# A change to a kernel

A Trainium2 kernel in raw Bass. Each change is traced through the code before it is run; then its result is given, and at the end why.

## The inputs

From the reference program:

~~~python
D_MODEL = 1024
BATCH = 1
SEQ = 1024
DEPTH = 1
DEC_BATCH = 8
DEC_SEQ = 8
PAST_LEN = 2048
PAGE_SIZE = 128
N_META = 16
N_HEADS = 16
HEAD_DIM = 64
N_KV_HEADS = 4
ATT_WIDTH = N_HEADS * HEAD_DIM
KV_WIDTH = N_KV_HEADS * HEAD_DIM
IDX_HEADS = 8
IDX_DIM = 64
TOPK_MAX = 256
Q_BLOCK = 128
GLA_HEADS = 4
GLA_DK = D_MODEL // 2 // GLA_HEADS
GLA_DV = D_MODEL // GLA_HEADS
GLA_KW = GLA_HEADS * GLA_DK
GLA_VW = GLA_HEADS * GLA_DV
GLA_GATE_RANK = 16
GLA_TAU = 16.0
GLA_CHUNK = 64
N_BRANCHES = 2
D_FF = 4 * D_MODEL
LN_EPS = 1e-5
DEEPNORM_ALPHA = (2 * DEPTH) ** 0.25
DEEPNORM_BETA = (8 * DEPTH) ** -0.25
IN_SIZES = (ATT_WIDTH, KV_WIDTH, KV_WIDTH, IDX_HEADS * IDX_DIM, IDX_DIM, IDX_HEADS,
            GLA_KW, GLA_KW, GLA_VW, GLA_VW, GLA_GATE_RANK, N_BRANCHES * D_MODEL)
IN_WIDTH = sum(IN_SIZES)
kernel_name = 'dsa_gla_gated_hybrid_step'
_drawn_inputs = setup_inputs
def setup_inputs(seed: int = 0) -> dict:
    key = jax.random.key(seed)
    ks = jax.random.split(key, 24)
    f32 = jnp.float32
    n_pages = PAST_LEN // PAGE_SIZE
    n_pool = (5 * DEC_BATCH * n_pages) // 4
    nrm = lambda kk, shape, scale=1.0: jax.random.normal(kk, shape, f32) * scale
    page_table = jax.random.permutation(ks[6], n_pool)[: DEC_BATCH * n_pages]
    page_table = page_table.reshape(DEC_BATCH, n_pages).astype(jnp.int32)
    return {
        'x_prompt': nrm(ks[0], (BATCH, SEQ, D_MODEL)),
        'x_sample': nrm(ks[1], (DEC_BATCH, DEC_SEQ, D_MODEL)),
        'cache_k': nrm(ks[2], (DEPTH, n_pool, PAGE_SIZE, N_KV_HEADS, HEAD_DIM)),
        'cache_v': nrm(ks[3], (DEPTH, n_pool, PAGE_SIZE, N_KV_HEADS, HEAD_DIM)),
        'cache_kidx': nrm(ks[4], (DEPTH, n_pool, PAGE_SIZE, IDX_DIM)),
        'state_gla': nrm(ks[5], (DEPTH, DEC_BATCH, GLA_HEADS, GLA_DK, GLA_DV)),
        'page_table': page_table,
        'meta_tokens': nrm(ks[7], (N_META, D_MODEL)),
        'ln_in_g': 1.0 + nrm(ks[8], (D_MODEL,), 0.02),
        'ln_in_b': nrm(ks[9], (D_MODEL,), 0.02),
        'w_in': nrm(ks[10], (DEPTH, D_MODEL, IN_WIDTH), D_MODEL ** -0.5),
        'w_gla_a2': nrm(ks[11], (DEPTH, GLA_GATE_RANK, GLA_KW), GLA_GATE_RANK ** -0.5),
        'b_gla_a': nrm(ks[12], (DEPTH, GLA_KW), 0.1),
        'gla_norm_g': 1.0 + nrm(ks[13], (DEPTH, GLA_DV), 0.02),
        'w_proj_attn': nrm(ks[14], (DEPTH, ATT_WIDTH, D_MODEL), ATT_WIDTH ** -0.5),
        'w_proj_gla': nrm(ks[15], (DEPTH, GLA_VW, D_MODEL), GLA_VW ** -0.5),
        'w_out': nrm(ks[16], (DEPTH, D_MODEL, D_MODEL), DEEPNORM_BETA * D_MODEL ** -0.5),
        'ln1_g': 1.0 + nrm(ks[17], (DEPTH, D_MODEL), 0.02),
        'ln1_b': nrm(ks[18], (DEPTH, D_MODEL), 0.02),
        'w_ff_up': nrm(ks[19], (DEPTH, D_MODEL, D_FF), D_MODEL ** -0.5),
        'w_ff_down': nrm(ks[20], (DEPTH, D_FF, D_MODEL), DEEPNORM_BETA * D_FF ** -0.5),
        'ln2_g': 1.0 + nrm(ks[21], (DEPTH, D_MODEL), 0.02),
        'ln2_b': nrm(ks[22], (DEPTH, D_MODEL), 0.02),
    }
def setup_inputs(seed=0):
    import zlib
    import numpy as np
    out = dict(_drawn_inputs(seed))
    spreads = {}
    factors = {'gla_norm_g': 24.468,
     'ln1_g': 2.737,
     'ln1_b': 2.785,
     'ln2_g': 7.604,
     'ln2_b': 7.785,
     'cache_k': 3.786,
     'cache_v': 2.982,
     'cache_kidx': 3.149}
    for name, (base, spread) in spreads.items():
        noise = np.random.default_rng([zlib.crc32(name.encode()), seed]).standard_normal(out[name].shape)
        drawn = base * np.exp(spread * noise) if base else spread * noise
        out[name] = jnp.asarray(drawn.astype(out[name].dtype))
    for name, factor in factors.items():
        out[name] = (out[name] * factor).astype(out[name].dtype)
    return out
~~~

## The kernel

This version passes the check below. Parts that the changes do not touch are left out, as marked.

~~~python
from contextlib import ExitStack
import numpy as np
import concourse.bass as bass
from concourse import mybir
F32 = mybir.dt.float32
F32R = mybir.dt.float32r
BF16 = mybir.dt.bfloat16
I32 = mybir.dt.int32
ALU = mybir.AluOpType
ACT = mybir.ActivationFunctionType
AX = mybir.AxisListType
P = 128
D = 1024
KC = D // P
SEQ, META, DB, DS = 1024, 16, 8, 8
TP = SEQ + META
TS = DB * DS
T = TP + TS
NT = -(-T // P)
N3 = T // 3
HD, NH, NKV, G = 64, 16, 4, 4
IH = 8
PAST, PAGE, NPG = 2048, 128, 16
NK = PAST + DS
TOPK = 256
GH, DK, DV, CH = 4, 128, 256, 64
RANK = 16
DFF = 4096
FB = DFF // 256
EPS = 1e-5
ALPHA = 2 ** 0.25
TAU = 16.0
NEG = -1e30
TAKEN = -3e38
UNIT = 2048
C_Q, C_K, C_V, C_QI, C_KI, C_GQ, C_GK, C_GV, C_OG, C_A1, C_GT = (
    0, 1024, 1280, 1536, 2048, 2120, 2632, 3144, 4168, 5192, 5208)
U_F1, U_Q, U_N, U_GATE, U_PA, U_PG, U_O, U_FF = 0, 4, 12, 21, 29, 33, 37, 41
N_UNITS = U_FF + 2 * FB
def is_natural(u):
    return U_N <= u < U_GATE or U_O <= u < U_FF
def is_filler(u):
    return U_Q <= u < U_PG
F_V = 6 * (U_N - U_Q)
F_N = F_V + NT
# ... lines 46 to 53 stand in the diff
    if hh < 0:
        return F_EARLY
    between = F_ATT - F_START - 2 * NH
    mid = min(max(hh + 1 - NH, 0), NH * (NT - 2))
    return F_START + min(hh + 1, NH) + between * mid // (NH * (NT - 2)) + max(hh + 1 - NH * (NT - 1), 0)
def fill_unit(f):
    if f < F_V:
        return U_Q + f // 6, f % 6, f % 6 == 5
    if f < F_GATE:
        return U_N + (f - F_V) // NT, (f - F_V) % NT, (f - F_V) % NT == NT - 1
    return U_GATE + (f - F_GATE) // 6, (f - F_GATE) % 6, (f - F_GATE) % 6 == 5
def fill_natural(f):
    return F_V <= f < F_GATE
def fill_to_sbuf(f):
    return F_V <= f < F_N
def fill_count(f):
    return sum(not fill_unit(j)[2] for j in range(f + 1))
def fill_stores(f):
    return sum(j % 3 == f % 3 and not fill_to_sbuf(j) for j in range(f))
def fill_unit_start(u):
    return next(f for f in range(N_FILL + 1) if f == N_FILL or fill_unit(f)[0] == u)
def fill_bank(f):
    if f < F_EARLY:
        return 7 if f % 2 == 0 else 3 if f < F_IDX else 6
    return 7
def idx_steps(g):
    i = 1 + g // IH
    return 0 if i < 2 else 1 if i < 5 else 2
def batches_of(i):
    return -(-(1 + (i + 1 if i < 8 else 0)) // 4)
def batches_before(hh, parity):
    return sum((batches_of(h // NH) + 1 - parity) // 2 for h in range(hh))
def halves_before(u):
# ... lines 87 to 104 left out
def build(nc, x_all, cache_k, cache_v, cache_kidx, state, page_table, ln_p, w_stream, w_a2, b_a,
# ... lines 106 to 108 left out
    with top:
# ... lines 110 to 116 left out
        def sem(name):
            return top.enter_context(nc.semaphore(name))
# ... lines 119 to 129 left out
        vs_d = dram("vs_d", (TS, NKV * HD))
        attT_d = dram("attT_d", (D, TP))
# ... lines 132 to 159 left out
        with ExitStack() as att:
# ... lines 161 to 163 left out
            with ExitStack() as b_st:
# ... lines 165 to 185 left out
                vnat = alloc(b_st, "vnat", [P, NT, NKV * HD])
# ... lines 187 to 191 left out
            kS, pP, ptb, oT, diag0 = region(
                ("kS", [P, NKV, 1056], F32R), ("pP", [P, 2, 1044]), ("ptb", [P, 2, 9 * P]), ("oT", [P, 2, P]),
# ... lines 194 to 201 left out
            ax = [kT3[:, 3, 0:TP], kT3[:, 2, 0:TP], axk[:, 0:TP], axq[:, 0, 0:TP]]
        gq, gk, kd, zz, bb, a1T, reset, gv, gvs, s0, sx, kem, qdm, at, ken, wa2, ba, dec, bd64, ostg, gst = region(
            ("gq", [P, T]), ("gk", [P, T]), ("kd", [P, T]), ("zz", [P, T]), ("bb", [P, T]),
            ("a1T", [RANK, T]), ("reset", [P, T], BF16), ("gv", [P, NT, DV]), ("gvs", [TS, DV]),
            ("s0", [P, DB, DV]), ("sx", [P, 4, DV]), ("kem", [TS, DB, DK]), ("qdm", [P, 576]),
            ("at", [P, 2, CH]), ("ken", [P, 2, DK]), ("wa2", [RANK, 512]), ("ba", [P, GH]),
            ("dec", [P, 25]), ("bd64", [TS, CH]), ("ostg", [P, 2, DV]), ("gst", [P, 2, T]))
        oin, ogin, gnb = region(("oin", [P, 4, D]), ("ogin", [P, 4, D]), ("gnb", [P, DV]))
        gst2, pst2, m_hi, m_lo = region(("gst2", [P, 2, T]), ("pst2", [P, 2, T]), ("m_hi", [P, KC, T], F32R),
                                        ("m_lo", [P, KC, T], F32R))
        lg1, lb1 = region(("lg1", [P, D]), ("lb1", [P, D]))
        a_hi, lg2, lb2 = region(("a_hi", [P, 2, 2, T], F32R), ("lg2", [P, D]), ("lb2", [P, D]))
        kraw = isc[:, mask_at(7):mask_at(7) + TP]
        knat = [isc[:, mask_at(6) + 384 * s:mask_at(6) + 384 * s + 384] for s in range(2)]
        raw_in = [sem("raw_in0"), sem("raw_in1")]
        w_split = sem("w_split")
        half_done, unit_done = sem("half_done"), sem("unit_done")
        evac = sem("evac")
        stage = sem("stage")
        consts = sem("consts")
        ln_in = sem("ln_in")
        x_in = [sem(f"x_in{i}") for i in range(5)]
        n_var, n_std, n_shift, n_z, n_g, n_h = (
            sem(n) for n in ("n_var", "n_std", "n_shift", "n_z", "n_g", "n_h"))
        h_out = sem("h_out")
        tr_ok, hi_ok, lo_ok = sem("tr_ok"), sem("hi_ok"), sem("lo_ok")
        st_out = [sem("st_out0"), sem("st_out1")]
        fill_mm, fill_ev = sem("fill_mm"), sem("fill_ev")
        fst_out = [sem(f"fst_out{i}") for i in range(3)]
        att_out = [sem("att_out0"), sem("att_out1")]
        al_in = [sem(f"al_in{i}") for i in range(4)]
        g_sig = sem("g_sig")
        kn_tr, kn_ok = sem("kn_tr"), sem("kn_ok")
        kn_out = [sem("kn_out0"), sem("kn_out1")]
        ks_in, ks_hi, ks_ok = sem("ks_in"), sem("ks_hi"), sem("ks_ok")
        q_in = [sem("q_in0"), sem("q_in1")]
        q_hi_ok, q_lo_ok = sem("q_hi_ok"), sem("q_lo_ok")
        ix_mm, ix_relu, ix_acc = sem("ix_mm"), sem("ix_relu"), sem("ix_acc")
        sx_in, wb_ok = sem("sx_in"), sem("wb_ok")
        kx_in = [sem("kx_in0"), sem("kx_in1")]
# ... lines 242 to 248 stand in the diff
        qk_ok, mx_ok, exp_ok = sem("qk_ok"), sem("mx_ok"), sem("exp_ok")
        def fill_at(f):
            return kT3[:, 3 if f < F_EARLY else 2, N3 * (f % 3):N3 * (f % 3) + N3]
        def probs_t(hh, c, n=1):
            if hh % 3 < 2:
                return ptb[:, hh % 3, P * c:P * c + P * n]
            return kT3[:, 3, P * c:P * c + P * n] if c < 8 else ptx[:, :]
        pt_tr, pt_a, pt_v, pv_ok, o_ev, p_ok = (
            sem(n) for n in ("pt_tr", "pt_a", "pt_v", "pv_ok", "o_ev", "p_ok"))
        d_set, d_cst = sem("d_set"), sem("d_cst")
        kg_in = [sem(f"kg_in{i}") for i in range(3)]
        vg_in = [sem(f"vg_in{i}") for i in range(4)]
        vn_in = [sem("vn_in0"), sem("vn_in1")]
        kt_tr, kt_a, kt_v, kt_qk = sem("kt_tr"), sem("kt_a"), sem("kt_v"), sem("kt_qk")
        d_qk, d_mx, d_exp, d_p, d_ptr, d_pa, d_pv, d_o, d_oev = (
            sem(n) for n in ("d_qk", "d_mx", "d_exp", "d_p", "d_ptr", "d_pa", "d_pv", "d_o", "d_oev"))
        d_oc, d_ot = sem("d_oc"), sem("d_ot")
        g_in = [sem("g_in0"), sem("g_in1")]
        s_done = sem("s_done")
        ga_set, ga_in, ga_z, ga_step, ga_e, ga_ready = (
            sem(n) for n in ("ga_set", "ga_in", "ga_z", "ga_step", "ga_e", "ga_ready"))
        ga_lg, ga_at, ga_am, ga_kn, ga_u, ga_s, ga_o, ga_oe, ga_head = (
            sem(n) for n in ("ga_lg", "ga_at", "ga_am", "ga_kn", "ga_u", "ga_s", "ga_o", "ga_oe", "ga_head"))
        ga_so, ga_q = sem("ga_so"), sem("ga_q")
        pa_mm, pa_ev, pa_out = sem("pa_mm"), sem("pa_ev"), sem("pa_out")
        ga_oo = [sem("ga_oo0"), sem("ga_oo1")]
        po_in = [sem(f"po_in{i}") for i in range(4)]
        po_set, po_v, po_sd, po_sl, po_ok, po_tr, po_hi, po_lo = (
            sem(n) for n in ("po_set", "po_v", "po_sd", "po_sl", "po_ok", "po_tr", "po_hi", "po_lo"))
        mg_hi, mg_lo, l_own = sem("mg_hi"), sem("mg_lo"), sem("l_own")
        l_tr, l_hi, l_lo = sem("l_tr"), sem("l_hi"), sem("l_lo")
        ln2_in = sem("ln2_in")
        f_relu, f_hi, f_lo, f_half, f_add = (
            sem(n) for n in ("f_relu", "f_hi", "f_lo", "f_half", "f_add"))
        def barrier(eng, n):
            eng.drain().then_inc(stage, 1)
            eng.wait_ge(stage, 4 * n)
        OT = [(i, P * i, P) for i in range(8)] + [(8, SEQ, META), (9, TP, TS)]
# ... lines 287 to 292 left out
        def _(pool):
# ... lines 294 to 301 left out
                (tri16[:, :], ALU.is_ge, NEG, [[-1, META]], 1),
                (causal[0:CH, :], ALU.is_ge, 0.0, [[1, CH]], -1),
                (causal[CH:P, :], ALU.is_ge, 0.0, [[1, CH]], -1),
                (d8[:, :, :], ALU.not_equal, 1.0, [[-DS, DB], [-1, DS]], 1)]
            for n, (tile, compare, fill, pattern, mult) in enumerate(selects):
                if n:
                    pool.wait_ge(consts, n)
                pool.affine_select(out=tile, in_=tile, compare_op=compare, fill=fill, base=0,
                                   pattern=pattern, channel_multiplier=mult).then_inc(consts, 1)
            pool.wait_ge(consts, 7)
            def split(s, landed, used):
                pool.wait_ge(raw_in[s], landed)
                if used is not None:
                    pool.wait_ge(unit_done, used)
                pool.tensor_tensor(pool_go[:, 0:1], pool_go[:, 1:2], pool_go[:, 1:2], ALU.mult)
                pool.tensor_copy(w_hi[:, s, :], raw[:, s, :])
                pool.drain()
                for c in range(4):
                    part = slice(512 * c, 512 * c + 512)
                    last = pool.tensor_tensor(w_lo[:, s, part], raw[:, s, part], w_hi[:, s, part].bitcast(F32),
                                              ALU.subtract)
                last.then_inc(w_split, 1)
            def shift(n0, x, b, tiles):
                for t in tiles:
                    r = rows_of(t)
                    pool.wait_ge(n_g, n0 + t + 1)
                    pool.tensor_tensor(x[:r, t, :], x[:r, t, :], b[:r, :], ALU.add).then_inc(n_h, 1)
            def split_units(u0, u1):
                with pool.Fori(u0 // 2, u1 // 2) as i:
                    for s in range(2):
                        split(s, 16 * i + 16, 2 * i + s - 1)
            shift(0, h_sb, lb, range(4))
            split(0, 16, None)
# ... lines 335 to 341 stand in the diff
                gather_keys(pool, kpg[gg % 3], cache_k, gg // 4, gg % 4, kg_in[gg % 3])
            def gather_v(b):
                for grp in range(4):
                    if b:
                        pool.wait_ge(s_done, 4 * (b - 1) + grp + 1)
                    gather_keys(pool, vpg[:, grp, :, :], cache_v, b, grp, vg_in[grp])
            pool.wait_ge(wb_ok, 1)
            pool.wait_ge(pv_ok, NH * 16)
            pool.wait_ge(mx_ok, NH * 8)
            gather_k(0)
            gather_k(1)
            pool.wait_ge(stage, 12)
            for gg in range(2, 5):
                gather_k(gg)
            gather_v(0)
            for b in range(DB):
                for gg in range(4 * b + 5, min(4 * b + 7, 4 * DB)):
                    gather_k(gg)
                if b in (2, 5):
                    u = U_PA - 1 + (b - 2) // 3
                    split(u % 2, 16 * (u // 2) + 16, u - 1)
                for gg in range(4 * b + 7, min(4 * b + 9, 4 * DB)):
                    gather_k(gg)
                if b + 1 < DB:
                    gather_v(b + 1)
            split_units(U_PA + 1, U_FF - 1)
            split((U_FF - 1) % 2, 16 * ((U_FF - 1) // 2) + 16, U_FF - 2)
            pool.wait_ge(ln2_in, 32)
            def scaled(t):
                r = rows_of(t)
                pool.wait_ge(n_z, NT + t + 1)
                pool.tensor_tensor(res[:r, t, :], res[:r, t, :], lg1[:r, :], ALU.mult)
                pool.drain()
# ... lines 375 to 377 left out
            split(U_FF % 2, 16 * (U_FF // 2) + 16, U_FF - 1)
            for t in L_POOL[5:]:
                scaled(t)
            pool.wait_ge(w_split, U_FF + 1)
            pool.wait_ge(n_h, NT + len(L_POOL))
            def low(a, c, his):
                pool.wait_ge(f_hi, his)
                pool.tensor_tensor(a_lo[:, a, c, :], rl[:, c, :], a_hi[:, a, c, :].bitcast(F32),
                                   ALU.subtract).then_inc(f_lo, 1)
            split(0, 16 * ((U_FF + 1) // 2) + 16, U_FF)
            low(0, 0, 1)
            split(1, 16 * ((U_FF + 2) // 2) + 16, U_FF + 1)
            low(0, 1, 2)
            low(1, 0, 3)
            split(0, 16 * ((U_FF + 3) // 2) + 16, U_FF + 2)
            low(1, 1, 4)
            with pool.Fori(0, (FB - 2) // 2) as i:
                for o in range(2):
                    u = U_FF + 4 + 2 * o
                    split(1, 32 * i + (16 * (u // 2) + 16), 4 * i + (u - 1))
                    low(o, 0, 4 * i + (5 + 2 * o))
                    split(0, 32 * i + (16 * ((u + 1) // 2) + 16), 4 * i + u)
                    low(o, 1, 4 * i + (6 + 2 * o))
            pool.wait_ge(w_split, N_UNITS)
            shift(NT, res, lb2, range(NT))
        @block.sync
        def _(sp):
            def load_unit(u, s, landed_before=None):
                if landed_before is not None:
                    sp.wait_ge(w_split, landed_before)
# ... lines 408 to 410 left out
            def load_units(u0, u1):
                for u in range(u0, u1):
                    load_unit(u, u % 2, u - 1 if u >= 2 else None)
# ... lines 414 to 421 left out
            load_units(0, 1)
            load_x(5, 8, 3)
            sp.dma_start(h_sb[0:80, 8, :], x_all[SEQ:T, :]).then_inc(x_in[4], 16)
            load_units(1, 2)
# ... lines 426 to 434 left out
            load_units(2, 4)
            barrier(sp, 1)
            def dup_keys(dst, src_rows, done):
                for half in range(2):
                    d = dst[HD * half:HD * half + HD, :]
                    sp.dma_start(d[:, 0:META], src_rows[:, SEQ:TP]).then_inc(done, 16)
                    sp.dma_start(d[:, META:TP], src_rows[:, 0:SEQ]).then_inc(done, 16)
# ... lines 442 to 444 left out
            sp.dma_start(wi_d, kT3[HD:HD + IH, 2, TP:T]).then_inc(misc_out, 16)
# ... lines 446 to 457 left out
            def load_sample(h):
                for b in range(2):
                    sp.dma_start(qiS2[HD * b:HD * b + HD, :, HD * b + DS * h:HD * b + DS * h + DS],
                                 qiT_d[HD * h:HD * h + HD, TP:T].rearrange(
# ... lines 462 to 476 left out
                    sp.dma_start(ki_p[at0:at0 + P, :], src[:, 256:320]).then_inc(s, 16)
                else:
                    sp.dma_start(k_p[0:META, :], src[0:META, 0:256]).then_inc(s, 16)
                    sp.dma_start(ki_p[0:META, :], src[0:META, 256:320]).then_inc(s, 16)
                    sp.dma_start(k_s, src[META:80, 0:256]).then_inc(s, 16)
                    sp.dma_start(ki_s, src[META:80, 256:320]).then_inc(s, 16)
            load_unit(6, 0, 5)
            sp.wait_ge(misc_out, 32)
            for b in range(2):
                sp.dma_start(knew[HD * b:HD * b + HD, :, :], kT3[0:HD, 2, TP:T].rearrange(
                    "d (r b t) -> d r b t", b=2, t=DS)[:, :, b, :]).then_inc(sx_in, 16)
            for i in range(3, 8):
                sp.wait_ge(q_lo_ok, i - 2)
                load_qi(i)
                if i == 4:
                    load_unit(7, 1, 6)
                if i < 7:
                    load_sample(2 * (i - 3))
                    load_sample(2 * (i - 3) + 1)
                    load_kx(i - 3)
            sp.wait_ge(kn_out[0], 32 * 4 + 64)
            sp.wait_ge(kn_out[1], 32 * 4)
            sp.wait_ge(ix_acc, 7 * IH)
            for q in range(4, 16):
                if q >= 8:
                    sp.wait_ge(kx_tr, q - 7)
                load_kx(q)
                if q in (7, 10, 13):
                    load_unit(8 + (q - 7) // 3, q % 2 == 0, 7 + (q - 7) // 3)
            load_units(11, 15)
            sp.wait_ge(fill_ev, F_N)
            sp.dma_start(v_p[META:TP, :].rearrange("(t p) c -> p t c", p=P), vnat[:, 0:8, :]).then_inc(misc_out, 16)
            sp.dma_start(v_p[0:META, :], vnat[0:META, 8, :]).then_inc(misc_out, 16)
# ... lines 510 to 521 stand in the diff
                r = P if i < 8 else META
                sp.wait_ge(o_ev, p + 1)
                sp.dma_start(attT_d[P * k:P * k + P, P * i:P * i + r], oT[:, p % 2, 0:r]).then_inc(att_out[p % 2], 16)
            for i in range(NT):
                r = rows_of(i)
                for n in range(NKV):
                    j = NKV * i + n
                    if j >= 2:
                        sp.wait_ge(cq_lo, j - 1)
                    for half in range(2):
                        sp.dma_start(qraw2[HD * half:HD * half + HD, j % 2, :, :r],
                                     q_v[:, G * n:G * n + G, P * i:P * i + r]).then_inc(cq_in[j % 2], 16)
                    if j >= 4:
                        store_pair(2 * (j - 4))
                        store_pair(2 * (j - 4) + 1)
                    while u < U_PA + 1 and fill_unit_start(u - 3) < fills_by(4 * (j - 2)):
                        load_unit(u, u % 2, u - 1)
                        u += 1
            sp.wait_ge(pv_ok, NH * 16)
            sp.wait_ge(mx_ok, NH * 8)
            for j in range(2):
                for n2 in range(2):
                    at0 = 512 * j + 256 * n2
                    sp.dma_start(qs[HD * n2:HD * n2 + HD, j, :, :],
                                 qT_d[at0:at0 + 256, TP:T].rearrange("(g d) t -> d g t", d=HD)).then_inc(d_cst, 16)
            for p in range(2 * (NKV * NT - 4), NH * NT // 2):
                store_pair(p)
            load_units(u, U_PA + 1)
            for half in range(2):
                sp.wait_ge(att_out[half], 16 * (NH * NT // 4))
            barrier(sp, 3)
            def load_att(c):
                if c >= 4:
                    sp.wait_ge(lo_ok, NT + c - 3)
                sp.dma_start(ax[c % 4], attT_d[P * c:P * c + P, :]).then_inc(al_in[c % 4], 16)
            load_att(0)
            for b in range(DB):
# ... lines 559 to 561 left out
                if b in (3, 6):
                    load_units(U_PA + b // 3, U_PA + b // 3 + 1)
# ... lines 564 to 569 left out
            load_units(U_PA + 3, U_PA + 4)
            barrier(sp, 4)
            def load_gates(dst, first, src2, dst2, base):
                for m in range(KC):
# ... lines 574 to 577 left out
                    if m % 2 == 1:
                        load_units(base + 4 + m // 2, base + 5 + m // 2)
# ... lines 580 to 587 left out
            for h in range(GH):
# ... lines 589 to 595 left out
                sp.dma_start(gv[0:META, 8, :], cols[SEQ:TP, :]).then_inc(ga_in, 16)
                sp.dma_start(gvs[:, :], cols[TP:T, :]).then_inc(ga_in, 16)
# ... lines 598 to 618 left out
            barrier(sp, 5)
# ... lines 620 to 625 left out
            barrier(sp, 6)
# ... lines 627 to 634 left out
            load_units(41, 45)
# ... lines 636 to 649 left out
        def _(pe):
            def unit_f(s, ready, free):
                pe.wait_ge(w_split, ready)
# ... lines 653 to 676 left out
            def unit_n(s, ready, free, t0):
                pe.wait_ge(w_split, ready)
# ... lines 679 to 693 left out
            barrier(pe, 1)
# ... lines 695 to 706 left out
            def fill(f, k0=0, k1=KC):
# ... lines 708 to 710 left out
                if k0 == 0:
                    if m == 0:
                        pe.wait_ge(w_split, u + 1)
                    if f >= F_EARLY:
# ... lines 715 to 797 left out
            for f in range(F_IDX + 38, F_EARLY):
                fill(f)
            barrier(pe, 2)
            def qk(hh):
# ... lines 802 to 810 left out
                for p in range(np_):
                    out, keys = ps[:r, bank + p, 0:w], kS[:, n, w * p:w * p + w]
# ... lines 813 to 817 left out
            def tr(hh, j):
# ... lines 819 to 825 left out
                for m, (at0, wid) in enumerate(chunks_of(i)[4 * j:4 * j + 4]):
                    slot = P * (m + j // 2)
                    last = pe.transpose(ps[:wid, 4 + j % 2, slot:slot + r], pP[:r, hh % 2, at0:at0 + wid], ident[:r, :r])
# ... lines 829 to 852 left out
            for f in range(F_EARLY, F_START):
                fill(f)
            pe.wait_ge(c_ks_ok, NKV)
            f = F_START
# ... lines 857 to 872 left out
            barrier(pe, 3)
# ... lines 874 to 888 left out
            for b in range(DB):
# ... lines 890 to 910 left out
                scores(4, lambda j: kT3[:, j, TP + DS * b:TP + DS * b + DS], DS, maskS[:, PAST:NK]).then_inc(d_qk, 1)
# ... lines 912 to 931 left out
                def av(j):
# ... lines 933 to 936 left out
                    for m in range(4 if j < 4 else 1):
                        for n in range(NKV):
# ... lines 939 to 951 left out
            barrier(pe, 4)
            def project(h, q):
                s = (U_PA + h) % 2
                if q == 0:
                    pe.wait_ge(w_split, U_PA + h + 1)
# ... lines 957 to 1049 left out
            barrier(pe, 5)
# ... lines 1051 to 1056 left out
            barrier(pe, 6)
# ... lines 1058 to 1060 left out
            pe.wait_ge(w_split, U_O + 1)
# ... lines 1062 to 1070 left out
            def normed(t):
                if t in L_OWN:
                    pe.wait_ge(l_own, L_OWN.index(t) + 1)
                else:
                    pe.wait_ge(n_h, NT + L_POOL.index(t) + 1)
# ... lines 1076 to 1080 left out
            for q, (u, t) in enumerate(BOTH):
                if t == 0:
                    pe.wait_ge(w_split, u + 1)
# ... lines 1084 to 1101 left out
            pe.wait_ge(w_split, U_FF + 1)
# ... lines 1103 to 1114 left out
            def up(s, ready, free):
                pe.wait_ge(w_split, ready)
# ... lines 1117 to 1129 left out
            def down(s, a, ready, hidden, adds):
                pe.wait_ge(w_split, ready)
# ... lines 1132 to 1155 left out
        def _(act):
# ... lines 1157 to 1161 left out
            def norm(which, x, transposed=None, ok=None, lag=4):
                n0 = NT * which
                for t in range(NT + (lag if ok else 1)):
# ... lines 1165 to 1174 left out
                    if ok and t >= lag:
# ... lines 1176 to 1179 left out
                        act.activation(xt_hi[:, :, P * u:P * u + r], src[:, :, :r], ACT.Copy).then_inc(ok, 1)
            norm(0, h_sb, tr_ok, hi_ok)
            barrier(act, 1)
            for e in range(8):
# ... lines 1184 to 1188 left out
                act.activation(dst.rearrange("p (n m) -> p n m", m=N3), ps[:, 3 * c:3 * c + 3, 0:N3], ACT.Copy).then_inc(evac, 1)
# ... lines 1190 to 1192 left out
            act.activation(kiS[:, 0:TP], kraw, ACT.Copy).then_inc(ks_hi, 1)
            def qi_hi(i):
# ... lines 1195 to 1197 left out
                act.activation(qhi[:, :, :], qraw[:, i % 2, :, :], ACT.Copy).then_inc(q_hi_ok, 1)
            def fill_out(f):
                u, m, last_one = fill_unit(f)
                if last_one:
                    act.wait_ge(unit_done, u + 1)
                else:
                    act.wait_ge(fill_mm, fill_count(f))
                src = ps[:, fill_bank(f), :]
                if fill_to_sbuf(f):
                    r = rows_of(m)
                    act.activation(vnat[:r, m, :], src[:r, 0:256], ACT.Copy).then_inc(fill_ev, 1)
                    return
                done = fst_out[f % 3]
                if fill_stores(f):
                    act.wait_ge(done, 16 * fill_stores(f))
                if fill_natural(f):
                    r, wid = rows_of(m), 256
                    col = 256 * (u - U_N - 1)
                    dst = gvog_d[P * m:P * m + r, col:col + 256]
                else:
                    r, wid = P, N3
                    into, row = (qT_d, 2 * (u - U_Q)) if u < U_N else (gate_d, 2 * (u - U_GATE))
                    row = P * (row + m // 3)
                    dst = into[row:row + P, N3 * (m % 3):N3 * (m % 3) + N3]
                act.activation(fill_at(f)[:r, 0:wid], src[:r, 0:wid], ACT.Copy).then_inc(fill_ev, 1)
                act.wait_ge(fill_ev, f + 1)
                act.dma_start(dst, fill_at(f)[:r, 0:wid]).then_inc(done, 16)
# ... lines 1225 to 1227 left out
            for i in range(1, 8):
                _, w, np_ = keys_of(i)
                for h in range(IH):
# ... lines 1231 to 1233 left out
                    act.wait_ge(ix_mm, g + 1)
                    if g >= 2:
                        act.wait_ge(ix_acc, g - 1)
                    act.activation(relu[:, g % 2, 0:w * np_].rearrange("p (n m) -> p n m", m=w),
                                   ps[:, 4 * (g % 2):4 * (g % 2) + np_, 0:w], ACT.Relu,
                                   scale=HD ** -0.5).then_inc(ix_relu, 1)
                    for f in range(step // KC, (step + idx_steps(g)) // KC):
                        fill_out(f)
                    step += idx_steps(g)
            act.wait_ge(ix_acc, 7 * IH)
            def pages_ev(q):
                act.wait_ge(kx_tr, q + 1)
                if q >= 2:
                    act.wait_ge(s_mm, q - 1)
                act.activation(kxT[:, q % 2, :], ps[:, q % 2, :], ACT.Copy).then_inc(kx_ev, 1)
            def sample_relu(q):
                w = 512 if q < 16 else 4 * DS
                act.wait_ge(s_mm, q + 1)
                if q >= 2:
                    act.wait_ge(i_mm, q - 1)
                act.activation(relu2[:, q % 2, 0:w], ps[:, 2 + q % 2, 0:w], ACT.Relu, scale=HD ** -0.5).then_inc(s_relu, 1)
            def sample_out(p):
                w = 512 if p < 4 else DS
                act.wait_ge(i_mm, min(4 * p + 4, 17))
                act.activation(iscS[:, 512 * p:512 * p + w], ps[0:TS, 4 + p % 2, 0:w], ACT.Copy).then_inc(i_ev, 1)
            for t in range(19):
                if t < 16:
                    pages_ev(t)
                if 1 <= t < 18:
                    sample_relu(t - 1)
                if t >= 2 and (t - 2) % 4 == 3 or t == 18:
                    sample_out((t - 2) // 4)
                for f in (F_IDX + 2 * t, F_IDX + 2 * t + 1):
# ... lines 1267 to 1282 stand in the diff
                if j >= 2:
                    act.wait_ge(qk_ok, G * (j - 1))
                act.activation(qh2[:, j % 2, :, :r], qraw2[:, j % 2, :, :r], ACT.Copy).then_inc(cq_hi, 1)
            def exp(hh):
                i = hh // NH
                r = rows_of(i)
                _, w, np_ = keys_of(i)
                act.wait_ge(mx_ok, hh + 1)
                part = pP[:r, hh % 2, 0:w * np_]
# ... lines 1292 to 1299 stand in the diff
            for hh in range(NH * NT):
                i = hh // NH
                if batches_of(i) > 1:
                    size = min(4, i + 2 - 4)
                    act.wait_ge(pt_tr, tr_before(hh) + 2)
                    act.activation(probs_t(hh, 4, size), ps[:, 5, 0:P * size], ACT.Copy).then_inc(pt_a, 1)
                if hh + 2 < NH * NT:
                    exp(hh + 2)
                if f < fills_by(hh):
                    fill_out(f)
                    f += 1
                if hh % G == G - 2 and (hh + 2) // G + 1 < NKV * NT:
                    q_split((hh + 2) // G + 1)
            barrier(act, 3)
            def att_hi(c):
                act.wait_ge(al_in[c % 4], 16 * (c // 4 + 1))
                act.activation(xt_hi[:, c, 0:TP], ax[c % 4], ACT.Copy).then_inc(hi_ok, 1)
            def kt_upper(gg):
                act.wait_ge(kt_tr, gg + 1)
                if gg >= 2:
                    act.wait_ge(kt_qk, gg - 1)
                act.activation(kt[:, gg % 2, 1, :], ps[:, 6, :], ACT.Copy).then_inc(kt_a, 1)
            kt_upper(0)
            kt_upper(1)
            for b in range(DB):
                kt_upper(4 * b + 2)
                kt_upper(4 * b + 3)
                if b == DB - 1:
                    att_hi(0)
                    att_hi(1)
                act.wait_ge(d_mx, b + 1)
                if b:
                    act.wait_ge(d_ptr, 5 * b)
                act.activation(pS[:, :], flat[:, 0:NK], ACT.Exp, bias=mx[:, 1:2], scale=HD ** -0.5,
# ... lines 1334 to 1337 left out
                if b + 1 < DB:
                    fill_out(F_ATT + 2 * b)
                    kt_upper(4 * b + 5)
                    fill_out(F_ATT + 2 * b + 1)
                for j in (1, 3):
# ... lines 1343 to 1347 left out
                    act.activation(ptS[:, 1, :], ps[:, 6, :], ACT.Copy).then_inc(d_pa, 1)
# ... lines 1349 to 1355 left out
            act.activation(xt_hi[:, :, TP:T], attT[:, :, :], ACT.Copy).then_inc(hi_ok, 1)
            barrier(act, 4)
# ... lines 1358 to 1363 left out
            for h in range(GH):
# ... lines 1365 to 1378 left out
                for n in range(11):
                    if n < 10:
# ... lines 1381 to 1386 left out
                        act.activation(ken[:r, e % 2, :], ps[:r, 2 + e % 2, 0:DK], ACT.Copy).then_inc(ga_kn, 1)
                    if n:
# ... lines 1389 to 1394 left out
                        act.activation(ostg[:r, e % 2, :], ps[:r, 6, 0:DV], ACT.Copy).then_inc(ga_oe, 1)
# ... lines 1396 to 1398 left out
            barrier(act, 5)
            act.wait_ge(po_v, 1)
            act.activation(ssq[:, :, :], ssq[:, :, :], ACT.Sqrt).then_inc(po_sd, 1)
            for n in range(12):
# ... lines 1403 to 1406 left out
                if n >= 2:
# ... lines 1408 to 1410 left out
                    act.activation(xt_hi[:, :, at0:at0 + r], src[:, :, :r], ACT.Copy).then_inc(po_hi, 1)
            barrier(act, 6)
            for m in range(KC + 2):
                if m >= 2:
                    act.wait_ge(evac, evacs_before(U_PG) + m - 1)
                    act.activation(m_hi[:, m - 2, :], gst2[:, m % 2, :], ACT.Copy).then_inc(mg_hi, 1)
                if m < KC:
                    sigmoid(gst2, m, 32, 64)
            for t in range(NT + 3):
                if t >= 3:
# ... lines 1421 to 1424 left out
                    act.activation(m_hi[:, :, P * u:P * u + r], src[:, :, :r], ACT.Copy).then_inc(l_hi, 1)
# ... lines 1426 to 1432 left out
            def hidden(a, halves, units, lows, used):
                for c in range(2):
# ... lines 1435 to 1444 left out
                    act.activation(a_hi[:, a, c, :], rl[:, c, :], ACT.Copy).then_inc(f_hi, 1)
# ... lines 1446 to 1454 left out
        def _(dve):
# ... lines 1456 to 1486 left out
            def lo_part(cols, slot, ok, x_hi=xt_hi, x_lo=xt_lo):
                n = cols.stop - cols.start
                src = flat[:, 1024 * slot:1024 * slot + 1024].rearrange("p (k n) -> p k n", n=P)
                dve.tensor_tensor(x_lo[:, :, cols], src[:, :, :n], x_hi[:, :, cols].bitcast(F32),
                                  ALU.subtract).then_inc(ok, 1)
# ... lines 1492 to 1512 left out
            barrier(dve, 1)
            dve.memset(kiS[:, TP:1056].bitcast(F32), 0.0)
# ... lines 1515 to 1531 left out
            lower = slice(HD, P)
            dve.tensor_tensor(kiS[lower, 0:TP], kraw[lower, :], kiS[lower, 0:TP].bitcast(F32),
                              ALU.subtract).then_inc(ks_ok, 1)
# ... lines 1535 to 1541 left out
            def qi_lo(i):
                dve.wait_ge(q_hi_ok, i)
                dve.tensor_tensor(qlo[:, :, :], qraw[:, i % 2, :, :], qhi[:, :, :].bitcast(F32),
                                  ALU.subtract).then_inc(q_lo_ok, 1)
# ... lines 1546 to 1595 left out
                    dve.scalar_tensor_tensor(at, lm, 1 << b, at, ALU.bitwise_and, ALU.bitwise_or)
                    dve.drain()
                dve.tensor_tensor(tk, at, sg, ALU.bitwise_xor)
                dve.drain()
            def select(which):
                c = slice(which[0], which[-1] + 1)
                counts(which, ALU.is_gt)
                dve.tensor_scalar(need[:, c], cnt[:, c], -1.0, float(TOPK), ALU.mult, ALU.add)
                dve.drain()
                for j in which:
                    x, m, r, n = sets[j]
                    eq = eqb[:r, 0:n]
                    dve.tensor_scalar(eq, x, take[:r, j:j + 1].bitcast(F32), None, ALU.is_equal)
                    dve.drain()
                    dve.tensor_tensor_scan(x, eq, eq, 0.0, ALU.add, ALU.max)
                    dve.drain()
                    dve.scalar_tensor_tensor(eq, x, need[:r, j:j + 1], eq, ALU.is_le, ALU.mult)
                    dve.drain()
                    if r == P:
                        dve.tensor_tensor(m, m, eq, ALU.add)
                        dve.drain()
                        dve.tensor_scalar(m, m, 1.0, -NEG, ALU.subtract, ALU.mult)
                    else:
                        dve.tensor_tensor(eq, m, eq, ALU.add)
                        dve.drain()
                        dve.tensor_scalar(m[:, 0:PAST].rearrange("s (g m p) -> s p g m", g=4, m=4),
                                          eq[:, 0:PAST].rearrange("s (p g m) -> s p g m", g=4, m=4),
                                          1.0, -NEG, ALU.subtract, ALU.mult)
                        dve.tensor_scalar(m[:, PAST:NK], eq[:, PAST:NK], 1.0, -NEG, ALU.subtract, ALU.mult)
                    dve.drain()
                    last, add = (m[:, n - P:n], tri[:, :]) if r == P else (m[:, PAST:NK], triS[:, :])
                    dve.tensor_tensor(last, last, add, ALU.add)
            dve.memset(cnt[:, :], 0.0)
# ... lines 1629 to 1634 stand in the diff
            select(range(7, 8))
            dve.memset(masks[:, 0:META], 0.0)
# ... lines 1637 to 1647 stand in the diff
            dve.memset(vnat[HD:P, 8, :], 0.0)
            dve.drain()
            def q_split(j):
                r = rows_of(j // NKV)
                dve.wait_ge(cq_hi, j + 1)
                dve.tensor_tensor(ql2[:, j % 2, :, :r], qraw2[:, j % 2, :, :r], qh2[:, j % 2, :, :r].bitcast(F32),
                                  ALU.subtract).then_inc(cq_lo, 1)
            def masked_max(hh):
                i = hh // NH
                r = rows_of(i)
                _, w, np_ = keys_of(i)
                bank = 0 if np_ == 3 else 2 * (hh % 2)
                mask = masks[:r, mask_at(i):mask_at(i) + w * np_] if i < 8 else tri16[:r, :]
                dve.wait_ge(qk_ok, hh + 1)
                if hh >= 2:
                    dve.wait_ge(pt_tr, tr_before(hh - 1))
                v = lambda a: a.rearrange("p (n m) -> p n m", m=w)
                dve.tensor_tensor_reduce(out=v(pP[:r, hh % 2, 0:w * np_]), in0=ps[:r, bank:bank + np_, 0:w],
                                         in1=v(mask), scale=-HD ** -0.5, scalar=3e38, op0=ALU.add, op1=ALU.min,
                                         accum_out=mx[:r, hh % 2:hh % 2 + 1]).then_inc(mx_ok, 1)
            def evac_p(hh, j):
                i = hh // NH
                dve.wait_ge(pt_tr, tr_before(hh) + j + 1)
                if j:
                    dve.tensor_copy(probs_t(hh, 8), ps[:, 4, P:2 * P]).then_inc(pt_v, 1)
                elif i < 8:
                    size = min(4, i + 2)
                    dve.tensor_copy(probs_t(hh, 0, size), ps[:, 4, 0:P * size]).then_inc(pt_v, 1)
                else:
                    dve.tensor_copy(probs_t(hh, 0)[:, 0:META], ps[:, 4, 0:META]).then_inc(pt_v, 1)
            def reciprocals(p):
                i, m = p // 8, 2 * p % NH
                r = rows_of(i)
# ... lines 1681 to 1700 left out
            for hh in range(NH * NT):
# ... lines 1702 to 1710 left out
                if hh % G == G - 1 and (hh + 1) // G + 1 < NKV * NT:
                    q_split((hh + 1) // G + 1)
            o_out(NH * NT // 2 - 1)
            barrier(dve, 3)
            def att_lo(c):
                dve.wait_ge(hi_ok, NT + c + 1)
                dve.tensor_tensor(xt_lo[:, c, 0:TP], ax[c % 4], xt_hi[:, c, 0:TP].bitcast(F32),
                                  ALU.subtract).then_inc(lo_ok, 1)
# ... lines 1719 to 1778 left out
            dve.tensor_tensor(xt_lo[:, :, TP:T], attT[:, :, :], xt_hi[:, :, TP:T].bitcast(F32), ALU.subtract)
            barrier(dve, 4)
# ... lines 1781 to 1791 left out
            def pa_gated(h, q):
                dve.wait_ge(unit_done if q == 5 else pa_mm, U_PA + h + 1 if q == 5 else 5 * h + q + 1)
# ... lines 1794 to 1801 left out
            dve.memset(reset[:, TP:T].rearrange("p (c n) -> p c n", n=DS)[:, :, 0:1], 0.0)
# ... lines 1803 to 1805 left out
            segs = [(0, SEQ, CH), (SEQ, TP, META), (TP, T, DS)]
            for h in range(GH):
# ... lines 1808 to 1812 left out
                dve.scalar_tensor_tensor(zz[:, :], zz[:, :], 0.0, kd[:, :], ALU.min, ALU.subtract)
# ... lines 1814 to 1828 left out
                for a, z, n in segs:
                    v = bb[:, a:z].rearrange("p (c n) -> p c n", n=n)
                    dve.tensor_tensor(zz[:, a:z].rearrange("p (c n) -> p c n", n=n),
                                      v[:, :, n - 1:n].broadcast_to((P, (z - a) // n, n)), v, ALU.subtract)
# ... lines 1833 to 1836 left out
                dve.tensor_copy(qdm[:, :].rearrange("p (b c) -> p b c", c=72)[:, :, 0:DS],
                                gq[:, TP:T].rearrange("p (b t) -> p b t", t=DS))
# ... lines 1839 to 1884 left out
            barrier(dve, 5)
# ... lines 1886 to 1905 left out
            barrier(dve, 6)
            for m in range(KC):
                gated(m, U_PG, gst2, pst2, KC)
                dve.wait_ge(mg_hi, m + 1)
                dve.tensor_tensor(m_lo[:, m, :], gst2[:, m % 2, :], m_hi[:, m, :].bitcast(F32), ALU.subtract).then_inc(mg_lo, 1)
# ... lines 1911 to 2008 left out
def kernel(**inputs):
# ... lines 2010 to 2014 left out
    arrays = {
        "x_all": f(np.concatenate([inp["x_prompt"][0], inp["meta_tokens"], inp["x_sample"].reshape(TS, D)])),
        "cache_k": f(inp["cache_k"][0].reshape(pool, PAGE, NKV * HD)),
        "cache_v": f(inp["cache_v"][0].reshape(pool, PAGE, NKV * HD)),
# ... lines 2019 to 2028 left out
    outs = [("y_p", (SEQ, D)), ("y_s", (TS, D)), ("k_p", (TP, 256)), ("v_p", (TP, 256)), ("ki_p", (TP, HD)),
# ... lines 2030 to 2036 left out
    return (r["y_p"].reshape(1, SEQ, D), r["y_s"].reshape(DB, DS, D),
            r["k_p"].reshape(1, 1, TP, NKV, HD), r["v_p"].reshape(1, 1, TP, NKV, HD), r["ki_p"].reshape(1, 1, TP, HD),
            r["st_p"].reshape(1, 1, GH, DK, DV), r["k_s"].reshape(1, DB, DS, NKV, HD),
            r["v_s"].reshape(1, DB, DS, NKV, HD), r["ki_s"].reshape(1, DB, DS, HD),
            r["st_s"].reshape(1, DB, GH, DK, DV))
~~~

## The check

Each version is built for the chip and then run in the instruction-level simulator with its race detector on. The run must end, and the outputs must be finite and agree with the reference within bounds. A version can fail by a data race, a semaphore race, a deadlock, NaN or inf, wrong values, a read of memory that it has not written, or a refusal by the build. The simulator fills memory that was never written with NaN and refuses most reads of bytes that still belong to an earlier tile.

## Change 1, to the kernel above

~~~diff
--- before.py
+++ after.py
@@ -46,8 +46,9 @@
 F_GATE = F_V + NT * (U_GATE - U_N)
 N_FILL = F_GATE + 6 * (U_PA - U_GATE)
 F_IDX = 9
-F_EARLY = F_V + 7 * NT
-F_START = F_EARLY + 6
+F_EARLY = F_V + 8 * NT
+F_START = F_EARLY + 2
+F_KEYS = [F_V + 5 * NT + 3 * n for n in range(NKV)]
 F_DEC = 2 * (DB - 1)
 F_ATT = N_FILL - F_DEC
 def fills_by(hh):
@@ -242,7 +243,7 @@
         kx_tr, kx_ev, s_mm, s_relu, i_mm, i_ev = (
             sem(n) for n in ("kx_tr", "kx_ev", "s_mm", "s_relu", "i_mm", "i_ev"))
         misc_out = sem("misc_out")
-        c_ks_hi, c_ks_ok = sem("c_ks_hi"), sem("c_ks_ok")
+        c_ks_free, c_ks_hi, c_ks_ok = sem("c_ks_free"), sem("c_ks_hi"), sem("c_ks_ok")
         c_ks_in = [sem("c_ks_in0"), sem("c_ks_in1")]
         cq_in = [sem("cq_in0"), sem("cq_in1")]
         cq_hi, cq_lo = sem("cq_hi"), sem("cq_lo")
@@ -335,7 +336,22 @@
             shift(0, h_sb, lb, range(4, NT))
             pool.wait_ge(n_h, NT)
             split(1, 16, None)
-            split_units(2, U_PA - 1)
+            def keys_lo(n):
+                pool.wait_ge(c_ks_hi, n + 1)
+                pool.tensor_tensor(kS[HD:P, n, 0:TP], pP[HD:P, n % 2, 0:TP], kS[HD:P, n, 0:TP].bitcast(F32),
+                                   ALU.subtract).then_inc(c_ks_ok, 1)
+            split_units(2, 18)
+            split(0, 16 * 9 + 16, 17)
+            pool.wait_ge(w_split, 19)
+            keys_lo(0)
+            keys_lo(1)
+            pool.wait_ge(c_ks_ok, 2)
+            split(1, 16 * 9 + 16, 18)
+            pool.wait_ge(w_split, 20)
+            keys_lo(2)
+            keys_lo(3)
+            pool.wait_ge(c_ks_ok, 4)
+            split_units(20, U_PA - 1)
             def gather_k(gg):
                 if gg >= 3:
                     pool.wait_ge(kt_tr, gg - 2)
@@ -510,12 +526,16 @@
             sp.dma_start(v_s, vnat[META:80, 8, :]).then_inc(misc_out, 16)
             sp.dma_start(vs_d, vnat[META:80, 8, :]).then_inc(misc_out, 16)
             u = fill_unit(F_EARLY)[0] + 3
-            load_units(15, u)
-            barrier(sp, 2)
+            load_units(15, 19)
+            sp.wait_ge(c_ks_free, 1)
             for n in range(NKV):
                 if n >= 2:
                     sp.wait_ge(c_ks_ok, n - 1)
                 dup_keys(pP[:, n % 2, :], kT3[HD * (n % 2):HD * (n % 2) + HD, n // 2, :], c_ks_in[n % 2])
+                if n == 1:
+                    load_units(19, 20)
+            load_units(20, u)
+            barrier(sp, 2)
             q_v = qT_d[0:1024, :].rearrange("(h d) t -> d h t", d=HD)
             def store_pair(p):
                 i, k = p // 8, p % 8
@@ -1267,16 +1287,13 @@
                     fill_out(f)
             for f in range(F_IDX + 38, F_EARLY):
                 fill_out(f)
+                if f in F_KEYS:
+                    n = F_KEYS.index(f)
+                    act.wait_ge(c_ks_in[n % 2], 64 * (n // 2 + 1))
+                    act.activation(kS[:, n, 0:TP], pP[:, n % 2, 0:TP], ACT.Copy).then_inc(c_ks_hi, 1)
             for s in range(3):
                 act.wait_ge(fst_out[s], 16 * sum(j % 3 == s and not fill_to_sbuf(j) for j in range(F_EARLY)))
             barrier(act, 2)
-            for f in range(F_EARLY, F_START - NKV):
-                fill_out(f)
-            for n in range(NKV):
-                act.wait_ge(c_ks_in[n % 2], 64 * (n // 2 + 1))
-                act.activation(kS[:, n, 0:TP], pP[:, n % 2, 0:TP], ACT.Copy).then_inc(c_ks_hi, 1)
-                fill_out(F_START - NKV + n)
-            act.wait_ge(c_ks_ok, NKV)
             def q_split(j):
                 r = rows_of(j // NKV)
                 act.wait_ge(cq_in[j % 2], 32 * (j // 2 + 1))
@@ -1292,8 +1309,10 @@
                 act.activation(part, part, ACT.Exp, bias=mx[:r, hh % 2:hh % 2 + 1], scale=-1.0,
                                accum_out=rsum[:r, hh % NH:hh % NH + 1])
                 act.drain().then_inc(exp_ok, 1)
+            fill_out(F_EARLY)
             q_split(0)
             q_split(1)
+            fill_out(F_EARLY + 1)
             exp(0)
             exp(1)
             f = F_START
@@ -1629,6 +1648,10 @@
             search(range(7), P)
             dve.wait_ge(i_ev, 5)
             select(range(7))
+            dve.drain()
+            for n in range(NKV):
+                dve.memset(kS[:, n, TP:1056].bitcast(F32), 0.0)
+            dve.drain().then_inc(c_ks_free, 1)
             dve.tensor_tensor(iscS[:, PAST:NK], iscS[:, PAST:NK], triS[:, :], ALU.add)
             dve.drain()
             search(range(7, 8), TS)
@@ -1637,11 +1660,6 @@
             dve.tensor_copy(masks[:, META:META + P], tri[:, :])
             dve.memset(masks[:, mask_at(7) + TP:IW], NEG)
             barrier(dve, 2)
-            for n in range(NKV):
-                dve.memset(kS[:, n, TP:1056].bitcast(F32), 0.0)
-                dve.wait_ge(c_ks_hi, n + 1)
-                dve.tensor_tensor(kS[lower, n, 0:TP], pP[lower, n % 2, 0:TP], kS[lower, n, 0:TP].bitcast(F32),
-                                  ALU.subtract).then_inc(c_ks_ok, 1)
             dve.memset(ps[:, 4, 0:P], 0.0)
             dve.memset(ones, 1.0)
             dve.wait_ge(misc_out, 16 * 6)
~~~

### Trace

1. The diff, in order.
 - Constants: `F_EARLY` becomes F_V + 8*NT, `F_START` becomes F_EARLY + 2, and `F_KEYS` is new.
 - `c_ks_free` is a new semaphore.
 - Pool: new `keys_lo`, and units 18 and 19 are peeled out of the split loop.
 - SP: key duplication into `pP` moves before barrier 2, with `load_units` cut at 19 and 20.
 - ACT: the high-part copies into `kS` move into the early fill loop. Its wait on `c_ks_ok` goes, and two fills bracket `q_split`.
 - DVE: the `kS` tail memsets move before barrier 2 and signal `c_ks_free`. Its subtraction is removed.

2. Constants. T = 1104, NT = 9, N3 = 368. F_V = 48, F_N = 57, F_GATE = 129, N_FILL = 177. `F_EARLY` goes from 111 to 120 and `F_START` from 117 to 122. `F_KEYS` = [93, 96, 99, 102]: the first three lie in unit 17 (m = 0, 3, 6) and the last in unit 18, m = 0. All lie in range(47, 120), so four `c_ks_hi` increments occur. F_ATT = 163. In `fills_by`, between = 163 - 122 - 32 = 9. At hh = 143 it gives 122 + 16 + 9 + 16 = 163. The count rises by at most one per head, as ACT's `if f < fills_by(hh)` needs.

3. Do the peeled splits keep thresholds? `split_units(2, 18)` covers units 2 to 17. Unit 18 is the tenth on slot 0: `16 * 9 + 16` = 160, used = 17, matching 2i + s - 1 at i = 9. Unit 19 on slot 1: 160 and 18. `split_units(20, 28)` resumes at i = 10. Every unit is split once and in order.

4. Can the engines lock?
 - SP's `load_units(15, 19)` ends with unit 18, which needs w_split 17. It then waits for `c_ks_free`.
 - DVE reaches that after `i_ev` 5, which ACT gives in the t loop before the fills from 47 on. No printed DVE line there waits for a later fill.
 - ACT fill 93 needs unit 17 split, which Pool has done. ACT then waits for c_ks_in[0] at 64.
 - SP sends n = 0 and n = 1, then loads unit 19 after w_split 18, already reached.
 - Pool splits unit 18 when unit_done is 17 (fill 92), then waits for c_ks_hi 1 and 2, given after fills 93 and 96.
 - `keys_lo(0)` frees SP's n = 2 and `keys_lo(1)` frees n = 3.

5. The later half. ACT at fill 99 waits for c_ks_in[0] = 128, whose sender needs only c_ks_ok 1. Pool's split of unit 19 needs unit_done 18, the end of fill 101, which does not need `keys_lo(2)`. Fill 102 uses unit 18, already split. ACT n = 3 waits for c_ks_in[1] = 128, which needs c_ks_ok 2. Pool then does `keys_lo(2)` and `keys_lo(3)`. Fills 103 to 110 use unit 18, and 111 to 119 use unit 19. No cycle appears.

6. SP before barrier 2. `fill_unit(120)[0]` = 20, so u = 23. Load 22 needs w_split 21, so unit 20 must be split; that needs unit_done 19, the end of fill 110. It precedes the barrier. After it, `fill_unit_start(20)` = 120 against fills_by(-8) = 120 is not less. At j = 2, fills_by(0) = 123 lets unit 23 load on w_split 22, whose split needs unit 19 done. Unit 24 starts only when 129 < fills_by, and unit 22's split needs fill 128. PE and ACT can reach that from earlier queries. Fills 120 and 121 need unit 20, which is split.

7. Is the `pP` slot reuse ordered? n = 2 overwrites slot 0 after c_ks_ok 1. Pool's subtraction waited for c_ks_hi 1, so ACT's read is also past. n = 3 is the same with 2. c_ks_in[0] has four DMAs of 16 per round, and round two starts after ACT passed 64. Thus no other increment can meet the first wait; the semaphore question closes.

8. Is Pool legal on `keys_lo`? Operands are `pP[HD:P, ...]`, `kS[HD:P, ...]`, all SBUF. The Trainium skill, "GPSIMD Engine Reference", warns that consecutive Pool instructions are not a barrier between cores. Here nothing is read that an earlier Pool instruction wrote, and partitions match on input and output. The F32R output with a bitcast F32 input is the form of `split`. Explicit waits on w_split 19 and 20 and c_ks_ok 2 and 4 surround the calls.

9. ACT lost `act.wait_ge(c_ks_ok, NKV)`. Can `pP` be overwritten while Pool reads it? `masked_max(0)` writes `pP` only after `qk_ok` 1. PE has `pe.wait_ge(c_ks_ok, NKV)` before its first `qk`. `exp(0)` follows `mx_ok` 1. The chain covers both. DVE's tail memsets at TP:1056 are ordered to PE by the drain and barrier 2, and are disjoint from 0:TP.

10. Fill staging. Fills 111 to 119 now stage in `kT3[:, 3]`, and ACT waits on every `fst_out` before barrier 2, computed to the new F_EARLY. Head 2 is the first user of that row through `probs_t`. Fills from 120 stage in row 2 after the barrier. `dup_keys` reads rows 0 and 1, untouched by staging. Banks: 118 uses 7, 119 uses 6, 120 and 121 use 7. PE's wait inside `fill` is partly left out, but its branch tests F_EARLY itself.

11. ACT order after barrier 2: fill 120, `q_split(0)`, `q_split(1)`, fill 121. PE issues fill 121 before `qk`, and may wait for fill_ev 121. SP supplies queries 0 and 1 without waiting on either, so ACT proceeds.

12. Does `kS` or `pP` lie on memory still live? `region(("kS", ...), ("pP", ...))` overlays earlier buffers. `i_ev` 5 ends the sample indexer's PE and ACT use, and `select(range(7))` plus a drain ends the use of the prompt scores `isc`. Among what remains live are `iscS`, `masks`, `triS` and the search scratch: `select(range(7, 8))` still writes `eqb[:64, 0:2056]` while DMAs fill `pP` and ACT fills `kS`. If `eqb` lies in the overlaid bytes, this is a data race. The lines that place `eqb` and the region base are left out, so the printed code shows no overlap. Signalling after the prompt selection fits `isc` being the overlaid buffer. The doubt stays as the main risk.

13. Semaphore count: the names printed come to roughly 156 with `c_ks_free`, below the 256 on the core, of which some are reserved.

14. Weighing. Thresholds, progress, slot reuse and first readers all close. The riskiest new access is the early write of `kS` and `pP` before barrier 2; `dve.drain().then_inc(c_ks_free, 1)` with `sp.wait_ge(c_ks_free, 1)` guards it, save for scratch whose placement is not printed. The forecast is a pass, with a data race as the alternative.

Verdict before the run: it passes the check (chance of passing: 70 in 100).

### Result

The version passed the check. It also gave the right result on a Trainium2 chip.

## Why change 1 passed

A near version failed with a data race:

~~~text
RaceCondition: Serialization hazard (Pool instruction with Q7 core 4 reading SBUF partitions 64-79 then Pool instruction with Q7 core 0 reading SBUF partitions 64-79): the earlier instruction is Pool instruction #142 and engine Pool is only synchronized with Pool instructions through #138 when the current instruction issues; two Q7 cores both reading, or both writing, the same 16 SBUF partitions at the same time can corrupt data and hang the Pool engine (seen on trn2 hardware). Make the Pool engine wait for the earlier instruction's completion before it issues the current one.
Earlier instruction:
[cut]
~~~

From that version to this one:

~~~diff
--- before.py
+++ after.py
@@ -343,9 +343,13 @@
             split_units(2, 18)
             split(0, 16 * 9 + 16, 17)
+            pool.wait_ge(w_split, 19)
             keys_lo(0)
             keys_lo(1)
+            pool.wait_ge(c_ks_ok, 2)
             split(1, 16 * 9 + 16, 18)
+            pool.wait_ge(w_split, 20)
             keys_lo(2)
             keys_lo(3)
+            pool.wait_ge(c_ks_ok, 4)
             split_units(20, U_PA - 1)
             def gather_k(gg):
~~~

The case turns on which Q7 core serves which partitions. In a Pool compute instruction the cores are counted from the operand's start partition. `split` covers partitions from 0, so core 4 serves 64-79. `keys_lo` takes `pP[HD:P, ...]` and `kS[HD:P, ...]`, which start at 64, so core 0 serves 64-79.

The Trainium skill's "GPSIMD Engine Reference" says consecutive Pool instructions are no barrier between cores. The message adds the rule that decides here: two cores both reading, or both writing, the same 16 partitions can corrupt data and hang Pool.

The near version lacks all four waits. Its message sets core 4 reading 64-79 against core 0 doing the same. Instruction #142 is likely the last subtraction of `split(0, 16 * 9 + 16, 17)`, and the later one likely `keys_lo(0)`. The drain inside `split` does not cover the four subtractions after it.

`pool.wait_ge(w_split, 19)` waits for the last of them. `pool.wait_ge(c_ks_ok, 2)`, `pool.wait_ge(w_split, 20)` and `pool.wait_ge(c_ks_ok, 4)` guard the other three changes of start partition. `keys_lo(0)` and `keys_lo(1)` share one start, so their cores agree. In the kernel before the change the subtraction ran on DVE, so this pairing did not exist.

The trace in hindsight. The forecast was right. Step 8 was the deciding place, but its reasons miss the hazard: "nothing is read that an earlier Pool instruction wrote" is true, yet two reads by different cores suffice. It lists the four waits without saying what they prevent. Step 14 therefore puts the main risk at the early writes of `kS` and `pP`.

Step 4's "already reached" is not shown: `w_split` 18 needs `unit_done` 16, which `c_ks_free` does not imply. SP may pause there, without a cycle.

The fill, unit and threshold figures recount correctly, as does the 156 in step 13. Step 12's doubt about `eqb` rested on left-out lines; the checker's pass reports no such race. Steps 6, 10 and 11 lean partly on left-out PE lines.

To carry over. When work at a new start partition moves onto Pool beside full-height Pool instructions, map the Q7 cores from each operand's start. Check for a completion wait at every change of start, even where both sides only read.
